# A change to a kernel

A Trainium2 kernel in raw Bass. Each change is traced through the code before it is run; then its result is given, and at the end why.

## The inputs

From the reference program:

~~~python
D_MODEL = 1024
BATCH = 1
SEQ = 256
DEPTH = 1
FOURIER_GROUPS = 4
FOURIER_GROUP_DIM = 128
D_FOURIER = FOURIER_GROUPS * FOURIER_GROUP_DIM
D_CONV = D_MODEL
CONV_WIDTH = 3
N_BRANCHES = 2
D_IN_PROJ = D_FOURIER + 3 * D_CONV + N_BRANCHES * D_MODEL
N_EXPERTS = 16
EC_CAPACITY = 2
D_EXPERT = 2048
N_MOD = 6
RMS_EPS = 1e-6
HEAD_DIM = 64
NSA_HEADS = 8
NSA_KV_GROUPS = 2
NSA_HPG = NSA_HEADS // NSA_KV_GROUPS
NSA_WIDTH = NSA_HEADS * HEAD_DIM
NSA_KV_WIDTH = NSA_KV_GROUPS * HEAD_DIM
CMP_LEN = 32
CMP_STRIDE = 16
CMP_HIDDEN = 2 * HEAD_DIM
SLC_BLOCK = 64
SLC_TOPN = 16
WINDOW = 512
MOBA_HEADS = 8
MOBA_WIDTH = MOBA_HEADS * HEAD_DIM
MOBA_BLOCK = 256
MOBA_TOPK = 3
TOTAL_HEADS = NSA_HEADS + MOBA_HEADS
Q_CHUNK = 32
COL_WIDTHS = (NSA_WIDTH, 6 * NSA_KV_WIDTH, 3 * NSA_HEADS, NSA_WIDTH, 3 * MOBA_WIDTH, MOBA_WIDTH, 2 * D_MODEL)
IN_COLS = NSA_WIDTH + 6 * NSA_KV_WIDTH + 3 * NSA_HEADS + NSA_WIDTH + 3 * MOBA_WIDTH + MOBA_WIDTH + 2 * D_MODEL
DEPTH_3 = 2
def setup_inputs(seed=0):
    out = dict(first_inputs(seed))
    for name, value in second_inputs(seed + 1).items():
        if name != "x":
            out[name + "_2"] = value
    for name, value in third_inputs(seed + 2).items():
        if name != "x":
            out[name + "_3"] = value
    return out
def setup_inputs(seed=0):
    import zlib
    import numpy as np
    out = dict(_drawn_inputs(seed))
    spreads = {}
    factors = {'g_norm_mix': 3.807,
     'b_gate': 8.0,
     'g_norm_moe': 5.534,
     'b_router': 8.0,
     'cmp_pe_k_2': 8.0,
     'na_rpb_3': 6.211,
     'diff_lambda_3': 6.296,
     'diff_subln_3': 2.78,
     'mla_q_norm_3': 8.0,
     'mla_kv_norm_3': 8.0}
    for name, (base, spread) in spreads.items():
        noise = np.random.default_rng([zlib.crc32(name.encode()), seed]).standard_normal(out[name].shape)
        drawn = base * np.exp(spread * noise) if base else spread * noise
        out[name] = __import__('jax').numpy.asarray(drawn.astype(out[name].dtype))
    for name, factor in factors.items():
        out[name] = (out[name] * factor).astype(out[name].dtype)
    return out
~~~

## The kernel

This version passes the check below. Parts that the changes do not touch are left out, as marked.

~~~python
import math
from contextlib import ExitStack
import numpy as np
import concourse.bass as bass
from concourse import mybir
ALU = mybir.AluOpType
ACT = mybir.ActivationFunctionType
AX_X = mybir.AxisListType.X
F32 = mybir.dt.float32
F32R = mybir.dt.float32r
P = 128
T = 256
TT = T // P
D = 1024
KT = D // P
# ... lines 16 to 24 left out
HD = 64
NCMP = (T - 32) // 16 + 1
# ... lines 27 to 33 stand in the diff
NA_SPAN = T // GRID_W
REL = 2 * T
# ... lines 36 to 87 left out
def names(prefix, n):
    return [f"{prefix}{i}" for i in range(n)]
PIECES = (names("ada", 12) + names("n1_", 4) + names("uf", 2) + names("dfta", 4) + names("dftb", 2)
# ... lines 91 to 93 left out
          + names("n3_", 4) + names("qa", 2) + ["kc", "ks", "vs", "kw", "vw", "gnsa", "za0", "hk", "za1", "kcT", "vcn"]
          + names("qb", 2) + names("kb", 2) + names("vb", 2) + names("zb", 2)
# ... lines 96 to 103 stand in the diff
LPN = len(LP)
assert LPN % 4 == 0
UNITS = (names("ada", 12) + names("win", 11) + names("wf", 2) + names("wc", 2) + names("wo", 2))
# ... lines 107 to 109 left out
UAT = {n: i for i, n in enumerate(UNITS)}
U2AT = {n: i for i, n in enumerate(UNITS2)}
L3 = names("win", 6) + names("wo", 2) + names("gu", 11) + names("dn", 6)
# ... lines 113 to 134 stand in the diff
LAST = {UAT[f"ada{i}"]: AT[f"ada{i}"] for i in range(12)}
LAST[UAT["win0"]] = AT["uf1"]
for _i in range(10):
    LAST[UAT[f"win{_i + 1}"]] = AT[("v", "b", "c", "ga", "gb")[_i // 2] + str(2 * (_i % 2) + 1)]
for _n in ("wf", "wc", "wo"):
    for _i in range(2):
        LAST[UAT[f"{_n}{_i}"]] = AT[f"{_n}{2 * _i + 1}"]
# ... lines 142 to 145 left out
CH1 = [(f"uf{h}", UAT["win0"], KT, 512, 256 * h, 256, 0, f"uf{h}") for h in range(2)]
for _b, _n in enumerate(("v", "b", "c", "ga", "gb")):
    CH1 += [(f"{_n}{h}", UAT["win1"] + 2 * _b + h // 2, KT, 512, 256 * (h % 2), 256, 0, f"{_n}{h}") for h in range(4)]
for _n, _k in (("wf", 4), ("wc", KT), ("wo", KT)):
    CH1 += [(f"{_n}{h}", UAT[f"{_n}{h // 2}"], _k, 512, 256 * (h % 2), 256, 0, f"{_n}{h}") for h in range(4)]
CH2 = [(f"qa{h}", U2AT["qa"], KT, 512, 256 * h, 256, 0, f"qa{h}") for h in range(2)]
CH2 += [("kc", U2AT["kv"], KT, 512, 0, 256, 0, "kc"), ("ksvs", U2AT["kv"], KT, 512, 256, 256, 0, "vs"),
        ("kwvw", U2AT["kvwg"], KT, 280, 0, 256, 0, "vw"), ("gnsa", U2AT["kvwg"], KT, 280, 256, 24, 0, "gnsa")]
CH2 += [(f"{n}{h}", U2AT[n], KT, 512, 256 * h, 256, 0, f"{n}{h}") for n in ("za", "qb", "kb", "vb", "zb") for h in range(2)]
CH2 += [(f"m{b}{h}", U2AT[f"mg{2 * (b == 'B') + h // 2}"], KT, 512, 256 * (h % 2), 256, 0, f"m{b}{h}")
        for b in "AB" for h in range(4)]
# ... lines 157 to 166 stand in the diff
assert len(CH3) % 2 == 0
C1AT, C2AT, C3AT = ({c[0]: i for i, c in enumerate(ch)} for ch in (CH1, CH2, CH3))
NSA_JOBS = [(br, h, t) for h in range(8) for br in ("cmp", "slc", "win") for t in range(TT)]
MOBA_JOBS = [("moba", h, t) for h in range(8) for t in range(TT)]
# ... lines 171 to 194 stand in the diff
            return ctx.enter_context(nc.sbuf_tensor(name, [parts, cols], F32))[:, :]
        def sem(name):
            return ctx.enter_context(nc.semaphore(name))
        def dram(name, shape):
            return nc.dram_tensor(name, shape, F32, kind="Internal").ap()
# ... lines 200 to 203 left out
        ring, ring_r = twice("ring", RINGM * SLOT)
        x = sb("x", TT * D).rearrange("p (t d) -> p t d", t=TT)
        xR = ctx.enter_context(nc.sbuf_tensor("xR", [P, 2 * KT * T], F32R))[:, :].rearrange("p (c k t) -> p c k t", c=2, k=KT)
# ... lines 207 to 211 left out
        arena, arena_r = twice("arena", ARENA)
# ... lines 213 to 216 left out
        def R(at, kt, c=2):
            return arena_r[:, at:at + c * kt * T].rearrange("p (c k t) -> p c k t", c=c, k=kt)
# ... lines 219 to 232 left out
        part = uf
# ... lines 234 to 309 left out
        pj = Place(p2.at)
        sbuf = pj(4 * T).rearrange("p (b n) -> p b n", b=4)
        pbuf = pj(2 * T).rearrange("p (b n) -> p b n", b=2)
# ... lines 313 to 315 left out
        qk = p3(12 * T).rearrange("p (k t) -> p k t", k=12)
# ... lines 317 to 322 left out
        cqT = p3(2 * T).rearrange("p (k t) -> p k t", k=2)
        ckvT = p3(T).rearrange("p (k t) -> p k t", k=1)
# ... lines 325 to 331 stand in the diff
        hsq = rp_.rearrange("p (t h n) -> p t h n", t=TT, h=4)
        rk = mt2[:, 512:512 + 4 * TT * 16].rearrange("p (c t n) -> p c t n", c=4, t=TT)
        pbuf3 = p3(2 * T).rearrange("p (b n) -> p b n", b=2)
        act_end = 3 * D + 2 * FT * T
        assert p3.at <= act_end
        p3.at = act_end
# ... lines 338 to 343 stand in the diff
            assert _p[0] <= 512
            return stat[:, _p[0] - n:_p[0]]
# ... lines 346 to 360 left out
        spare = small(NJ3)
# ... lines 362 to 413 left out
        def chunk(blk, c):
            _, n, kt, width, c0, cols, at, _ = (CH1, CH2, CH3)[blk][c]
            lo = (n % RING) * SLOT + at
            w, low = (t[:, lo:lo + kt * width].rearrange("p (k c) -> p k c", k=kt)[:, :, c0:c0 + cols]
                      for t in (ring, ring_r))
            h0 = RING * SLOT + (c % 2) * 2048
            high = ring_r[:, h0:h0 + kt * cols].rearrange("p (k c) -> p k c", k=kt)
            return w, high, low
# ... lines 422 to 429 left out
        def piece(eng, i, l=None):
# ... lines 431 to 434 left out
        def bank_free(eng, i, l=None):
            if i >= 4:
                if l is None:
                    eng.wait_ge(g_free[i % 4], i // 4)
                else:
                    eng.wait_ge(g3_free[i % 4], l * (LPN // 4) + i // 4)
# ... lines 441 to 446 left out
        def G(i):
            return psum[:, i % 4, :]
        def halves(blk, c):
            kt = (CH1, CH2, CH3)[blk][c][2]
            return (slice(0, kt // 2), slice(kt // 2, kt))
        def piece_used(eng, blk, c, l=None):
# ... lines 453 to 470 left out
        class High(Splitter):
            def split(self, c, i):
                blk, l = self.blk, self.l
# ... lines 474 to 483 left out
                w, high, _ = chunk(blk, c)
                k = halves(blk, c)[i]
                nc.scalar.copy(high[:, k, :], w[:, k, :]).then_inc(c_high[blk], 1)
        class Low(Splitter):
            def split(self, c, i):
                blk, l = self.blk, self.l
# ... lines 490 to 492 left out
                self.eng.wait_ge(c_high[blk], base + (2 * c + i + 1))
                nc.vector.tensor_tensor(low[:, k, :], w[:, k, :], high[:, k, :].bitcast(F32),
                                        ALU.subtract).then_inc(c_low[blk], 1)
        def job3(j, l):
            kind, h, c, t = JOBS3[j]
# ... lines 498 to 532 left out
        def _(sp):
# ... lines 534 to 629 left out
            for nm, c0 in (("za", 1304), ("qb", 1816), ("kb", 2328), ("vb", 2840), ("zb", 3352), ("mg0", 3864),
                           ("mg1", 4376), ("mg2", 4888), ("mg3", 5400)):
                w2cols(nm, c0, 512)
# ... lines 633 to 639 left out
            for l in range(LAYERS):
                def unit3(name, *moves):
                    n = L3AT[name]
                    if n < RING and l == 0:
                        prev = max(m for m in LAST2 if m % RING == n)
                        sp.wait_ge(g_ready, LAST2[prev] + 1)
                    else:
                        m, ll = (n - RING, l) if n >= RING else (n + len(L3) - RING, l - 1)
                        if m in LAST3:
                            sp.wait_ge(g3_ready, ll * LPN + LAST3[m] + 1)
                        else:
                            sp.wait_ge(w3_dn, ll * 10 + 2 * (m - L3AT["dn0"]) + 2)
                    for d, src in moves:
                        sp.dma_start(d, src).then_inc(w3_ready[n % RING], 16)
                def dst3(n, kt, c, at=0):
# ... lines 655 to 666 stand in the diff
                    for h in range(8):
                        for t in range(TT):
# ... lines 669 to 671 left out
                unit3("win5", (dst3(L3AT["win5"], KT, 512), kcols(a["w_in_3"], 1536, 512)))
                for i in range(2):
                    unit3(f"wo{i}", (dst3(L3AT[f"wo{i}"], KT, 512), kcols(a["w_o_3"], 512 * i, 512)))
                for i in range(11):
                    n = L3AT[f"gu{i}"]
                    d = dst3(n, KT, 512)
                    unit3(f"gu{i}", (d[:, :, 0:256], kcols(a["w_gate_3"], 256 * i, 256)),
                          (d[:, :, 256:512], kcols(a["w_up_3"], 256 * i, 256)))
                for i in range(6):
                    kt = min(4, FT - 4 * i)
                    unit3(f"dn{i}", (dst3(L3AT[f"dn{i}"], kt, D), kcols(a["w_down_3"], 0, D, 4 * i, kt)))
# ... lines 683 to 686 left out
        def _(pool):
# ... lines 688 to 737 left out
            def roots(dst_, src, widths, sq, ms, need, at):
                pool.wait_ge(sq, need)
                for lo, hi, w in widths:
                    o = nc.gpsimd.tensor_scalar(dst_[:, lo:hi], src[:, lo:hi], 1.0 / w, EPS, ALU.mult, ALU.add)
                    o.then_inc(ms, 1)
                pool.wait_ge(ms, at)
                n = widths[-1][1]
                return nc.gpsimd.tensor_tensor(dst_[:, 0:n], dst_[:, 0:n], halfs[:, 0:n], ALU.pow)
            for l in range(LAYERS):
                roots(rstd, ssq, [(0, 2, D)], n3_sq, n3_ms, l * 4 + 2, l * 2 + 1).then_inc(n3_rstd, 1)
                roots(hrstd, hstat, [(0, 2, 256), (2, 4, P)], h_sq, h_ms, l * 4 + 4, l * 2 + 2).then_inc(h_rstd, 1)
                if l + 1 < LAYERS:
                    pool.wait_ge(k_done, l * NJ3 + 8)
# ... lines 751 to 756 left out
        def _(act):
            def squares(xn, src=x, sq=n_sq, done=None):
                for t in range(TT):
                    if done is not None:
                        act.wait_ge(done, t + 1)
# ... lines 762 to 770 left out
            for u in range(12):
# ... lines 772 to 775 left out
                nc.scalar.copy(part[:, u % 2, :], G(i)).then_inc(g_free[i % 4], 1)
# ... lines 777 to 850 left out
            high.ahead(C2AT["kwvw"])
            take("vw", vw, src=lambda g: two(g[:, 0:2 * P]))
            high.ahead(C2AT["gnsa"])
            take("gnsa", gn, ACT.Sigmoid, src=lambda g: two(g[:, 0:48]))
            high.ahead(C2AT["za0"])
            take("za0", zA[:, :, 0:256], ACT.Silu, src=two)
            take("hk", hk[:, :, 0:2 * NCMP], ACT.Silu, src=lambda g: two(g[:, 0:64])[:, :, 0:2 * NCMP])
            high.ahead(C2AT["za1"])
# ... lines 859 to 867 left out
            def probs_of(j, J, turned, used, probs, base=0, pbuf=pbuf):
# ... lines 869 to 871 left out
                    act.wait_ge(used, base + (j - 1))
# ... lines 873 to 879 stand in the diff
                    exp_of(n, job2(n), j_min, j_exp)
                    continue
                if kind == "split":
                    high.half(*n)
                    continue
# ... lines 885 to 887 left out
                elif n[:2] == "qb":
                    take(n, qbT[:, 2 * h:2 * h + 2, :], scale=-SC, src=two)
                elif n[:2] == "kb":
                    take(n, kbT[:, 2 * h:2 * h + 2, :], src=two)
                elif n[:2] == "vb":
# ... lines 893 to 895 left out
            for j in (NJ2 - 2, NJ2 - 1):
# ... lines 897 to 900 left out
            high.ahead(C2AT["mB3"])
            for q in range(2):
                for nm in ("wa", "wb"):
                    for h in (2 * q, 2 * q + 1):
                        high.ahead(C2AT[f"{nm}{h}"])
            for h in range(4):
                high.ahead(C2AT[f"wo2_{h}"])
# ... lines 908 to 910 left out
            Q = {"qa0": (0, -SC), "ka0": (2, 1.0), "qb0": (4, -((HD // 2) ** -0.5)), "kb0": (6, 1.0), "qc0": (8, -SC),
                 "kc0": (10, 1.0)}
            with act.Fori(0, LAYERS) as l:
                act.wait_ge(x4_done, l + 1)
# ... lines 915 to 921 stand in the diff
                        exp_of(n, job3(n, l), k_min, k_exp, l * NJ3, sbuf3)
                        continue
                    if kind == "split":
                        high.half(*n)
                        continue
                    if n in Q:
                        at, sc = Q[n]
                        take(n, qk[:, at:at + 2, :], scale=sc, src=two, l=l)
                    elif n in ("va0", "vb0", "vc0"):
                        take(n, v3[:, "abc".index(n[1]), :, :], src=two, l=l)
                    elif n == "cq":
                        take(n, cqn, src=two, l=l)
                    elif n == "ckv":
                        take(n, ckvn, src=lambda g: two(g[:, 0:2 * P]), l=l)
                    elif n == "kr":
                        take(n, krn, src=lambda g: two(g[:, 0:64]), l=l)
                        nc.scalar.drain()
                        for t in range(TT):
                            nc.scalar.activation(cqT[:, t, :], cqn[:, t, :], ACT.Square,
                                                 accum_out=hstat[:, t:t + 1]).then_inc(h_sq, 1)
                            nc.scalar.activation(ckvT[:, 0, t * P:t * P + P], ckvn[:, t, :], ACT.Square,
                                                 accum_out=hstat[:, 2 + t:3 + t]).then_inc(h_sq, 1)
                    elif n[:2] == "uq":
# ... lines 945 to 976 left out
        def _(pe):
            def mm(o, l, r, s=True, e=True):
                return nc.tensor.matmul(o, l, r, start=s, stop=e)
            def unit(n):
                pe.wait_ge(w_ready[n % RING], landed(n))
            def ready(o, l):
                return o.then_inc(g_ready if l is None else g3_ready, 1)
            def rows(i, w, kt, c0, width, xs, l=None):
                bank_free(pe, i, l)
                for t in range(TT):
                    for k in range(kt):
                        o = mm(G(i)[:, t * width:(t + 1) * width], xs[:, k, t * P:t * P + P], w[:, k, c0:c0 + width],
                               k == 0, k == kt - 1)
                return ready(o, l)
            def split_ready(blk, name, l):
                c = (C1AT, C2AT, C3AT)[blk][name]
                pe.wait_ge(c_low[blk], (0 if l is None else l * (2 * len(CH3))) + 2 * (c + 1))
                return chunk(blk, c)[1:]
            def product(o, lhs, rhs, first, last):
                (lh, ll), (rh, rl) = lhs, rhs
                mm(o, lh, rh, first, False)
                mm(o, lh, rl, False, False)
                return mm(o, ll, rh, False, last)
# ... lines 1000 to 1029 stand in the diff
                    bank_free(pe, i, l)
                    for m in range(2):
# ... lines 1032 to 1035 left out
                    ready(o, l)
# ... lines 1037 to 1041 left out
            mm(psum[0:8, 7, :], t5tab[0:32, :], t5hot[0:32, :]).then_inc(v_used, 1)
            pe.wait_ge(rel_src, 1)
            pe.wait_ge(c_act, 1)
            def mod_second(u):
                taken(pe, AT[f"ada{u}"])
                if u not in GATE_UNITS:
                    for s in range(4):
                        o = mm(psum[:, 4, 4 * u + s:4 * u + s + 1], part[:, u % 2, s * P:s * P + P], ones[:, 0:1])
                    o.then_inc(mod_mm, 1)
                else:
# ... lines 1052 to 1054 left out
                    mm(psum[:, 6 + r % 2, :], ones, part[:, u % 2, :]).then_inc(mod_mm, 1)
# ... lines 1056 to 1069 left out
            xs = (xR[:, 0], xR[:, 1])
# ... lines 1071 to 1206 left out
            mm(G(i)[:, 0:2 * NCMP], w[:, 0:P], hk[:, 0, 0:2 * NCMP]).then_inc(g_ready, 1)
            i = AT["vcn"]
            bank_free(pe, i)
            for g in range(2):
                o = mm(G(i)[0:NCMP, g * HD:g * HD + HD], hk[:, 1, g * NCMP:g * NCMP + NCMP], w[:, P:P + HD])
            o.then_inc(g_ready, 1)
            def scores(j, J, s_, m_, base=0):
                if j >= 2:
                    pe.wait_ge(m_, base + (j - 1))
                mm(psum[:, 4 + j % 2, 0:sum(J["widths"])], J["q"], J["k"]).then_inc(s_, 1)
            def turn(j, J, x_, p_, t_, base=0, sbuf=sbuf):
# ... lines 1218 to 1221 left out
                for i, w in enumerate(J["widths"]):
# ... lines 1223 to 1226 left out
            def values(j, J, p_, d_, o_, base=0, pbuf=pbuf):
# ... lines 1228 to 1231 left out
                for i, w in enumerate(J["widths"]):
                    o = mm(psum[:, 7, 0:HD], pbuf[0:w, j % 2, i * P:i * P + P], J["v"][i], i == 0, i == n - 1)
# ... lines 1234 to 1240 stand in the diff
                    scores(n, job2(n), j_s, j_min)
                    if n >= 2:
                        turn(n - 2, job2(n - 2), j_exp, j_p, j_t)
# ... lines 1244 to 1251 stand in the diff
            values(NJ - 1, job2(NJ - 1), j_p, j_done, j_o)
            for h in range(4):
                pe.wait_ge(y_done, h // 2 + 1)
                i = AT[f"yt{h}"]
                bank_free(pe, i)
# ... lines 1257 to 1263 left out
            for q in range(2):
                for b, nm in ((0, "wa"), (1, "wb")):
                    for h in (2 * q, 2 * q + 1):
                        cols3(AT[f"{nm}{h}"], 1, f"{nm}{h}", (yR[:, 0], yR[:, 1]), k0=4 * b,
                              first=AT[f"yt{2 * b}"] if h == 0 else None)
            for h in range(4):
                rows3(AT[f"wo2_{h}"], 1, f"wo2_{h}", xs, counted=m_done if h == 0 else None)
            with pe.Fori(0, LAYERS) as l:
                def unit3(n):
                    pe.wait_ge(w3_ready[n % RING], landed3(n, l))
                def W3(n, kt, c, at=0):
                    return slot(n)[:, at:at + kt * c].rearrange("p (k c) -> p k c", k=kt)
                pe.wait_ge(n3_xn, l * 2 + 1)
# ... lines 1277 to 1283 stand in the diff
                            done.add(br)
                            need = {"na": ("qa0", "ka0", "va0"), "diff": ("qb0", "kb0", "vb0"),
                                    "dil": ("qc0", "kc0", "vc0"), "mla": ("qm0", "qm1", "km0", "km1", "ukv0", "ukv1")}[br]
                            taken(pe, *[LAT[m] for m in need], l=l)
                        scores(n, job3(n, l), k_s, k_min, l * NJ3)
                        if n >= 2:
                            turn(n - 2, job3(n - 2, l), k_exp, k_p, k_t, l * NJ3, sbuf3)
# ... lines 1291 to 1302 stand in the diff
                        rows3(i, 2, "ckvkr", xs, l, c0=P, width=32)
                    elif n in ("cqT", "ckvT"):
                        pe.wait_ge(lat_n, l + 1)
                        bank_free(pe, i, l)
                        for m in range(2 if n == "cqT" else 1):
                            for t in range(TT):
                                src = (cqn if n == "cqT" else ckvn)[:, t, m * P:m * P + P]
                                o = nc.tensor.transpose(G(i)[:, m * T + t * P:m * T + t * P + P], src, ident)
                        ready(o, l)
                    elif n[:2] == "uq":
# ... lines 1313 to 1319 stand in the diff
                    elif n[:3] == "ukv":
# ... lines 1321 to 1327 stand in the diff
                        for m in range(2):
                            for t in range(TT):
                                src = (qdn if n[0] == "q" else kcat)[:, t, 2 * int(n[-1]) + m, :]
                                o = nc.tensor.transpose(G(i)[0:96, m * T + t * P:m * T + t * P + P], src, ident)
                        ready(o, l)
                for j in (NJ3 - 2, NJ3 - 1):
                    turn(j, job3(j, l), k_exp, k_p, k_t, l * NJ3, sbuf3)
                    values(j - 1, job3(j - 1, l), k_p, k_done, k_o, l * NJ3, pbuf3)
                values(NJ3 - 1, job3(NJ3 - 1, l), k_p, k_done, k_o, l * NJ3, pbuf3)
                pe.wait_ge(mix_done, l + 1)
                turn_x(LAT["mix0"], mix, l)
                for h in range(4):
                    rows3(LAT[f"wo3_{h}"], 2, f"wo3_{h}", (mixR[:, 0], mixR[:, 1]), l,
                          first=LAT["mix0"] if h == 0 else None)
                pe.wait_ge(n3_xn, l * 2 + 2)
                turn_x(LAT["n5_0"], mix, l)
                for i in range(22):
                    cols3(LAT[f"gu{i}"], 2, f"gu{i}", xs, l, first=LAT["n5_0"] if i == 0 else None)
                for q in range(4):
                    bank_free(pe, LAT[f"down{q}"], l)
                for c in range(FT // 2):
                    wh, wl = split_ready(2, f"dn{c}", l)
                    pe.wait_ge(act_done, l * 11 + (c + 1))
                    for k in range(2):
                        kk = 2 * c + k
                        for q in range(4):
                            ts, hs = slice(q // 2 * P, q // 2 * P + P), slice(512 * (q % 2), 512 * (q % 2) + 512)
# ... lines 1355 to 1361 left out
        def _(dve):
            v = nc.vector
            xs = (xR[:, 0], xR[:, 1])
# ... lines 1365 to 1370 left out
            def modulated(first, A, B, l=None, whole=None):
                for h in range(4):
# ... lines 1373 to 1385 left out
                    o.then_inc((g_free if l is None else g3_free)[i % 4], 1)
# ... lines 1387 to 1468 left out
            for nm, gate in (("wf", gaT), ("wc", gbT)):
                for h in range(4):
# ... lines 1471 to 1477 left out
                    if nm == "wc":
# ... lines 1479 to 1482 left out
                        parts(temp(h), xs, slice(2 * h, 2 * h + 2)).then_inc(z_done, 1)
# ... lines 1484 to 1610 left out
            def least(j, J, s_, t_, m_, base=0, sbuf=sbuf):
# ... lines 1612 to 1621 left out
                elif J["bias"] is None:
# ... lines 1623 to 1628 left out
            def finish(j, J, x_, o_, d_, base=0):
# ... lines 1630 to 1633 left out
                if J["coef"] is not None:
# ... lines 1635 to 1637 left out
                if J["first"]:
                    v.tensor_scalar(J["out"], psum[:, 7, 0:HD], jrec[:, b:b + 1], None, ALU.mult).then_inc(d_, 1)
# ... lines 1640 to 1646 stand in the diff
                        finish(n - 3, job2(n - 3), j_exp, j_o, j_done)
                    if n == len(NSA_JOBS) + 4:
# ... lines 1649 to 1651 left out
                elif kind == "split":
                    low.half(*n)
            for j in range(NJ2 - 3, NJ2):
# ... lines 1655 to 1658 left out
            for h in range(4):
                i = AT[f"yt{h}"]
                piece(dve, i)
                parts(pair(G(i)), (yR[:, 0], yR[:, 1]), slice(2 * h, 2 * h + 2)).then_inc(g_free[i % 4], 1)
            low.ahead(C2AT["mB3"])
            for q in range(2):
                for nm, gate in (("wa", mAT), ("wb", mBT)):
                    for h in (2 * q, 2 * q + 1):
                        i = AT[f"{nm}{h}"]
                        piece(dve, i)
# ... lines 1669 to 1672 left out
                        if nm == "wb":
# ... lines 1674 to 1677 left out
                            parts(temp(h), xs, slice(2 * h, 2 * h + 2)).then_inc(m_done, 1)
# ... lines 1679 to 1708 left out
            with dve.Fori(0, LAYERS) as l:
# ... lines 1710 to 1715 left out
                def normed3(need):
                    dve.wait_ge(n3_rstd, need)
                    for t in range(TT):
                        o = v.tensor_scalar(mix[:, t, :], x[:, t, :], rstd[:, t:t + 1], None, ALU.mult)
# ... lines 1720 to 1722 left out
                for i in range(2):
# ... lines 1724 to 1741 stand in the diff
                        low.half(*n)
                        continue
                    if n == "kr":
                        dve.wait_ge(h_rstd, l + 1)
                        taken(dve, LAT["cq"], LAT["ckv"], l=l)
# ... lines 1747 to 1750 left out
                    elif n in ("cqT", "ckvT"):
                        i = LAT[n]
                        piece(dve, i, l)
                        if n == "cqT":
                            for m in range(2):
                                o = v.tensor_scalar(cqT[:, m, :], G(i)[:, m * T:m * T + T], Bm[:, m:m + 1], None, ALU.mult)
                        else:
                            o = v.tensor_scalar(ckvT[:, 0, :], G(i)[:, 0:T], Bm[:, 2:3], None, ALU.mult)
                        o.then_inc(g3_free[i % 4], 1)
                    elif n == "uq1":
                        taken(dve, LAT["uq0"], LAT["uq1"], l=l)
# ... lines 1762 to 1797 left out
                for i in range(11):
# ... lines 1799 to 1805 left out
                    low.ahead(C3AT[f"gu{2 * i + 1}"])
                for c in range(FT // 2):
                    low.ahead(C3AT[f"dn{c}"])
                for q in range(4):
                    i = LAT[f"down{q}"]
                    piece(dve, i, l)
                    xs = x[:, q // 2, 512 * (q % 2):512 * (q % 2) + 512]
                    v.tensor_tensor(xs, G(i), xs, ALU.add).then_inc(g3_free[i % 4], 1)
# ... lines 1814 to 1819 left out
INPUTS = ["x", "c", "w_ada", "b_ada", "g_norm_mix", "w_in", "b_gate", "w_fourier", "w_conv", "w_conv_out", "w_o",
          "g_norm_moe", "w_router", "b_router", "w_gate_e", "w_up_e", "w_down_e", "g_final", "norm_pre_2", "w_in_2",
          "cmp_pe_k_2", "cmp_w1_k_2", "cmp_w2_k_2", "cmp_pe_v_2", "cmp_w1_v_2", "cmp_w2_v_2", "w_branch_a_2",
          "w_branch_b_2", "w_o_2", "norm_post_2", "attn_norm_3", "w_in_3", "na_rpb_3", "diff_lambda_3",
          "diff_subln_3", "mla_q_norm_3", "w_uq_3", "mla_kv_norm_3", "w_ukv_3", "t5_table_3", "w_o_3", "ffn_norm_3",
          "w_gate_3", "w_up_3", "w_down_3", "final_norm_3"]
# ... lines 1826 to 1832 stand in the diff
    handles = {n: nc.dram_tensor("in_" + n, v.shape, mybir.dt.from_np(v.dtype), kind="ExternalInput").ap()
               for n, v in arrays.items()}
    out = nc.dram_tensor("out", (1, T, D), F32, kind="ExternalOutput").ap()
# ... lines 1836 to 1838 left out
~~~

## The check

Each version is built for the chip and then run in the instruction-level simulator with its race detector on. The run must end, and the outputs must be finite and agree with the reference within bounds. A version can fail by a data race, a semaphore race, a deadlock, NaN or inf, wrong values, a read of memory that it has not written, or a refusal by the build. The simulator fills memory that was never written with NaN and refuses most reads of bytes that still belong to an earlier tile. The race detector takes semaphore waits and drains, with what follows from them, as order. Queue order serves between TensorE's matmuls and transposes, except in the row-tile case below; on another engine it does not order a compute instruction's write after an earlier compute instruction's read, whatever the distance. It also counts as data races, when nothing orders them, two engines on one PSUM bank and 32-partition quadrant, reads included; two matmuls from different row tiles of one tiling mode into one bank and quadrant; and two Pool instructions in which different Q7 cores both read or both write the same 16 partitions, the cores being counted from each operand's start partition. A wait on an engine's compute instruction covers its earlier compute instructions. Most reads of SBUF or PSUM bytes last written under another tensor's name are refused, padding included.

## Change 1, to the kernel above

~~~diff
--- before.py
+++ after.py
@@ -27,7 +27,7 @@
 DFF = ((8 * D + 3 * 256 - 1) // (3 * 256)) * 256
 FT = DFF // P
 LAYERS = 2
-ARENA = 19728
+ARENA = 21800
 GATE_UNITS = (4, 5, 10, 11)
 NDIL = ((128, 1), (512, 4), (2048, 16))
 GRID_W, NA_ROWS, NA_COLS = 64, 8, 16
@@ -96,8 +96,8 @@
           + names("mA", 4) + names("mB", 4) + names("yt", 4)
           + ["wa0", "wa1", "wb0", "wb1", "wa2", "wa3", "wb2", "wb3"] + names("wo2_", 4))
 AT = {n: i for i, n in enumerate(PIECES)}
-LP = (names("n4_", 4) + ["qa0", "ka0", "va0", "qb0", "kb0", "vb0", "vc0", "cq", "ckv", "kr", "qc0", "kc0", "cqT", "ckvT"]
-      + names("uq", 2) + names("ukv", 2) + names("qm", 2) + names("km", 2) + names("mix", 4) + names("wo3_", 4)
+LP = (names("n4_", 4) + ["cq", "ckv", "kr", "qa0", "cqT", "ckvT", "ka0"] + names("uq", 2) + names("ukv", 2) + ["va0"]
+      + names("qm", 2) + names("km", 2) + ["qb0", "kb0", "vb0", "qc0", "kc0", "vc0"] + names("mix", 4) + names("wo3_", 4)
       + names("n5_", 4) + names("gu", 22) + names("down", 4))
 assert len(AT) == len(PIECES)
 LAT = {n: i for i, n in enumerate(LP)}
@@ -113,22 +113,35 @@
 L3AT = {n: i for i, n in enumerate(L3)}
 assert len(L3) % RING == 0
 JOBS3 = ([("na", h, 0, t) for h in range(4) for t in range(TT)]
+         + [("mla", h, 0, t) for h in range(4) for t in range(TT)]
          + [("diff", h, c, t) for h in range(4) for t in range(TT) for c in range(2)]
-         + [("dil", h, 0, t) for h in range(4) for t in range(TT)]
-         + [("mla", h, 0, t) for h in range(4) for t in range(TT)])
+         + [("dil", h, 0, t) for h in range(4) for t in range(TT)])
 NJ3 = len(JOBS3)
-NMLA = 4 * TT
-_first = ["qa0", "ka0", "va0"]
-_rest = ["qb0", "kb0", "vb0", "vc0", "cq", "ckv", "kr", "qc0", "kc0", "cqT", "ckvT", "uq0", "uq1", "ukv0", "ukv1", "qm0", "qm1", "km0", "km1"]
-PLAN3 = [("piece", n) for n in _first]
-for _i, _n in enumerate(_rest):
-    PLAN3.append(("piece", _n))
-    PLAN3 += [("job", j) for j in range((NJ3 - NMLA) * _i // len(_rest), (NJ3 - NMLA) * (_i + 1) // len(_rest))]
-PLAN3 += [("job", j) for j in range(NJ3 - NMLA, NJ3)]
-PARTS3 = {L3AT["win4"]: 3}
+LAST_DIFF = max(j for j, job in enumerate(JOBS3) if job[0] == "diff")
+FIRST_T5 = min(j for j, job in enumerate(JOBS3) if job[0] in ("diff", "dil"))
+def parted(n, count):
+    return [("part", n, r, count) for r in range(count)] + [("piece", n)]
+def woven(pieces, count, jobs):
+    out, done, total = [], 0, len(pieces) * count
+    for i, n in enumerate(pieces):
+        for r in range(count):
+            out.append(("part", n, r, count))
+            if r == count - 1:
+                out.append(("piece", n))
+            upto = len(jobs) * (i * count + r + 1) // total
+            out += [("job", j) for j in jobs[done:upto]]
+            done = upto
+    return out
+PLAN3 = []
+for _n in LP[LAT["cq"]:LAT["qb0"]]:
+    PLAN3 += parted(_n, 1)
+PLAN3 += woven(("qb0", "kb0", "vb0"), 8, range(0, 16))
+PLAN3 += woven(("qc0", "kc0", "vc0"), 8, range(16, 32))
+PLAN3 += [("job", j) for j in range(32, NJ3)]
+PARTS3 = {L3AT["win2"]: 3}
 PARTS3.update({L3AT[f"gu{i}"]: 2 for i in range(11)})
-LAST3 = {L3AT[u]: LAT[p] for u, p in (("win0", "ka0"), ("win1", "qb0"), ("win2", "vb0"), ("win3", "cq"),
-                                      ("win4", "ukv1"), ("win5", "kc0"), ("wo0", "wo3_1"), ("wo1", "wo3_3"),
+LAST3 = {L3AT[u]: LAT[p] for u, p in (("win0", "kr"), ("win1", "ka0"), ("win2", "vc0"), ("win3", "qb0"),
+                                      ("win4", "vb0"), ("win5", "kc0"), ("wo0", "wo3_1"), ("wo1", "wo3_3"),
                                       ("dn5", "down3"))}
 LAST3.update({L3AT[f"gu{i}"]: LAT[f"gu{2 * i + 1}"] for i in range(11)})
 LAM_INIT = [0.8 - 0.6 * math.exp(-0.3 * l) for l in range(LAYERS)]
@@ -157,10 +170,10 @@
 CH2 += [(f"w{b}{2 * q + m}", U2AT[f"ab{q}"], 4, 512, 256 * m, 256, 2048 * (b == "b"), f"w{b}{2 * q + m}")
         for q in range(2) for b in "ab" for m in range(2)]
 CH2 += [(f"wo2_{h}", U2AT[f"wo2_{h // 2}"], KT, 512, 256 * (h % 2), 256, 0, f"wo2_{h}") for h in range(4)]
-CH3 = [(n, i // 2, KT, 512, 256 * (i % 2), 256, 0, n)
-       for i, n in enumerate(("qa0", "ka0", "va0", "qb0", "kb0", "vb0", "vc0", "cq"))]
-CH3 += [("ckvkr", 4, KT, 160, 0, 160, 0, "kr")]
-CH3 += [(n, 5, KT, 512, 256 * i, 256, 0, n) for i, n in enumerate(("qc0", "kc0"))]
+CH3 = [("cq", L3AT["win0"], KT, 416, 0, 256, 0, "cq"), ("ckvkr", L3AT["win0"], KT, 416, 256, 160, 0, "kr")]
+CH3 += [(n, L3AT[("win1", "win3", "win4", "win5")[i // 2]], KT, 512, 256 * (i % 2), 256, 0, n)
+        for i, n in enumerate(("qa0", "ka0", "va0", "qb0", "kb0", "vb0", "qc0", "kc0"))]
+CH3 += [("vc0", L3AT["win2"], KT, 256, 0, 256, 0, "vc0")]
 CH3 += [(f"wo3_{h}", L3AT[f"wo{h // 2}"], KT, 512, 256 * (h % 2), 256, 0, f"wo3_{h}") for h in range(4)]
 CH3 += [(f"gu{i}", L3AT[f"gu{i // 2}"], KT, 512, 256 * (i % 2), 256, 0, f"gu{i}") for i in range(22)]
 CH3 += [(f"dn{i}", L3AT[f"dn{i // 2}"], 2, D, 0, D, 2 * D * (i % 2), f"dn{i}") for i in range(11)]
@@ -171,24 +184,25 @@
 JOBS2 = NSA_JOBS + MOBA_JOBS
 _tail = (names("qb", 2) + names("kb", 2) + names("vb", 2) + names("zb", 2) + names("mA", 4)
          + names("mB", 4))
-PLAN2 = []
 NJ2 = len(JOBS2)
-for _i, _n in enumerate(_tail):
-    PLAN2.append(("piece", _n))
-    PLAN2 += [("job", j) for j in range(len(JOBS2) * _i // len(_tail), len(JOBS2) * (_i + 1) // len(_tail))]
-def with_splits(plan, chunks):
+PLAN2 = woven(_tail, 4, range(NJ2))
+def with_splits(plan, chunks, after):
     last = {c[7]: i for i, c in enumerate(chunks)}
-    own = [n for kind, n in plan if kind == "piece" and n in last]
+    own = [item[1] for item in plan if item[0] == "piece" and item[1] in last]
     full = []
-    for kind, n in plan:
-        if kind == "piece" and n in own[1:]:
-            full += [("split", (last[n] + 1, i)) for i in range(2)]
-        if (kind, n) == ("piece", "cqT"):
+    for item in plan:
+        full.append(item)
+        if item[0] == "part" and item[1] in own[1:]:
+            n, r, count = item[1:]
+            if r == 0:
+                full.append(("split", (last[n] + 1, 0)))
+            if r == min(1, count - 1):
+                full.append(("split", (last[n] + 1, 1)))
+        if item == ("job", after):
             full += [("split", (last[own[-1]] + 2, i)) for i in range(2)]
-        full.append((kind, n))
     return full
-PLAN2 = with_splits(PLAN2, CH2)
-PLAN3 = with_splits(PLAN3, CH3)
+PLAN2 = with_splits(PLAN2, CH2, None)
+PLAN3 = with_splits(PLAN3, CH3, 34)
 def program(nc, a, cst_at, out):
     with ExitStack() as ctx:
         def sb(name, cols, parts=P):
@@ -325,7 +339,6 @@
         qdn = p3(TT * 4 * 96).rearrange("p (t h n) -> p t h n", t=TT, h=4)
         kcat = p3(TT * 4 * 96).rearrange("p (t h n) -> p t h n", t=TT, h=4)
         vd = p3(TT * T).rearrange("p (t n) -> p t n", t=TT)
-        qmT, kmT = qk[:, 0:4, :], qk[:, 4:8, :]
         mix = p3(TT * D).rearrange("p (t d) -> p t d", t=TT)
         rp_ = mt2[:, 0:512]
         rp = rp_.rearrange("p (c t h n) -> p c t h n", c=4, t=TT, h=4)
@@ -338,6 +351,8 @@
         t5b = p3(8 * TT * T).rearrange("p (h t n) -> p h t n", h=8, t=TT)
         pj.at = p3.at
         sbuf3 = pj(4 * T).rearrange("p (b n) -> p b n", b=4)
+        qmT = pj(4 * T).rearrange("p (k t) -> p k t", k=4)
+        kmT = pj(4 * T).rearrange("p (k t) -> p k t", k=4)
         silu = [sbuf3[:, 2 * b:2 * b + 2, :].rearrange("p b n -> p (b n)") for b in range(2)]
         def small(n, _p=[0]):
             _p[0] += n
@@ -655,12 +670,14 @@
                     return slot(n)[:, at:at + kt * c].rearrange("p (k c) -> p k c", k=kt)
                 def kcols(w, c0, n, k0=0, kt=KT):
                     return w[l, k0 * P:(k0 + kt) * P, c0:c0 + n].rearrange("(k p) n -> p k n", p=P)
-                for i, c0 in enumerate((0, 512, 1024, 2048)):
-                    unit3(f"win{i}", (dst3(L3AT[f"win{i}"], KT, 512), kcols(a["w_in_3"], c0, 512)))
-                n = L3AT["win4"]
-                unit3("win4", (dst3(n, KT, 160), kcols(a["w_in_3"], 2560, 160)),
-                      (dst3(n, 2, 384, KT * 160), kcols(a["w_uq_3"], 0, 384, 0, 2)),
-                      (dst3(n, 1, 512, KT * 160 + 768), kcols(a["w_ukv_3"], 0, 512, 0, 1)))
+                unit3("win0", (dst3(L3AT["win0"], KT, 416), kcols(a["w_in_3"], 2304, 416)))
+                unit3("win1", (dst3(L3AT["win1"], KT, 512), kcols(a["w_in_3"], 0, 512)))
+                n = L3AT["win2"]
+                unit3("win2", (dst3(n, KT, 256), kcols(a["w_in_3"], 2048, 256)),
+                      (dst3(n, 2, 384, KT * 256), kcols(a["w_uq_3"], 0, 384, 0, 2)),
+                      (dst3(n, 1, 512, KT * 256 + 768), kcols(a["w_ukv_3"], 0, 512, 0, 1)))
+                for i in (3, 4):
+                    unit3(f"win{i}", (dst3(L3AT[f"win{i}"], KT, 512), kcols(a["w_in_3"], 512 * (i - 2), 512)))
                 if l == 0:
                     sp.wait_ge(x4_done, 1)
                     sp.wait_ge(rel_rep, 16)
@@ -873,7 +890,9 @@
                 w = J["widths"]
                 d = pbuf[0:w[0], b, 0:len(w) * P]
                 nc.scalar.copy(d, psum[0:w[0], 6, 0:len(w) * P]).then_inc(probs, 1)
-            for kind, n in PLAN2:
+            for kind, n, *_ in PLAN2:
+                if kind == "part":
+                    continue
                 if kind == "job":
                     if n >= 2:
                         probs_of(n - 2, job2(n - 2), j_t, j_o, j_p)
@@ -915,7 +934,9 @@
                 squares(mix, sq=n3_sq)
                 high = High(act, 2, l)
                 high.ahead(-1)
-                for kind, n in PLAN3:
+                for kind, n, *_ in PLAN3:
+                    if kind == "part":
+                        continue
                     if kind == "job":
                         if n >= 2:
                             probs_of(n - 2, job3(n - 2, l), k_t, k_o, k_p, l * NJ3, pbuf3)
@@ -1000,30 +1021,35 @@
             def follow(first, k, l):
                 if first is not None and k % 2 == 0:
                     taken(pe, first + k // 2, l=l)
-            def rows3(i, blk, name, xs, l=None, c0=0, width=256, first=None, counted=None):
-                wh, wl = split_ready(blk, name, l)
+            def opened(i, blk, name, l, r):
+                if r > 0:
+                    return chunk(blk, (C1AT, C2AT, C3AT)[blk][name])[1:]
+                w = split_ready(blk, name, l)
+                bank_free(pe, i, l)
+                return w
+            def part_of(n, kt, r, count):
+                steps = [(m, k) for m in range(n) for k in range(kt)]
+                return steps[len(steps) * r // count:len(steps) * (r + 1) // count]
+            def rows3(i, blk, name, xs, l=None, c0=0, width=256, first=None, counted=None, r=0, count=1):
+                wh, wl = opened(i, blk, name, l, r)
                 kt = wh.shape[1]
-                bank_free(pe, i, l)
-                for t in range(TT):
+                for t, k in part_of(TT, kt, r, count):
                     ts = slice(t * P, t * P + P)
-                    for k in range(kt):
-                        follow(first if t == 0 else None, k, l)
-                        if counted is not None and t == 0 and k % 2 == 0:
-                            pe.wait_ge(counted, k // 2 + 1)
-                        o = product(G(i)[:, t * width:(t + 1) * width], (xs[0][:, k, ts], xs[1][:, k, ts]),
-                                    (wh[:, k, c0:c0 + width], wl[:, k, c0:c0 + width]), k == 0, k == kt - 1)
-                return ready(o, l)
-            def cols3(i, blk, name, xs, l=None, c0=0, ms=2, k0=0, first=None):
-                wh, wl = split_ready(blk, name, l)
+                    follow(first if t == 0 else None, k, l)
+                    if counted is not None and t == 0 and k % 2 == 0:
+                        pe.wait_ge(counted, k // 2 + 1)
+                    o = product(G(i)[:, t * width:(t + 1) * width], (xs[0][:, k, ts], xs[1][:, k, ts]),
+                                (wh[:, k, c0:c0 + width], wl[:, k, c0:c0 + width]), k == 0, k == kt - 1)
+                return ready(o, l) if r == count - 1 else o
+            def cols3(i, blk, name, xs, l=None, c0=0, ms=2, k0=0, first=None, r=0, count=1):
+                wh, wl = opened(i, blk, name, l, r)
                 kt = wh.shape[1]
-                bank_free(pe, i, l)
-                for m in range(ms):
+                for m, k in part_of(ms, kt, r, count):
                     cs = slice(c0 + m * P, c0 + m * P + P)
-                    for k in range(kt):
-                        follow(first if m == 0 else None, k, l)
-                        o = product(G(i)[:, m * T:m * T + T], (wh[:, k, cs], wl[:, k, cs]),
-                                    (xs[0][:, k0 + k, :], xs[1][:, k0 + k, :]), k == 0, k == kt - 1)
-                return ready(o, l)
+                    follow(first if m == 0 else None, k, l)
+                    o = product(G(i)[:, m * T:m * T + T], (wh[:, k, cs], wl[:, k, cs]),
+                                (xs[0][:, k0 + k, :], xs[1][:, k0 + k, :]), k == 0, k == kt - 1)
+                return ready(o, l) if r == count - 1 else o
             def turn_x(first, src, l=None):
                 for h in range(4):
                     i = first + h
@@ -1234,7 +1260,7 @@
                 o.then_inc(o_, 1)
             NJ = len(JOBS2)
             taken(pe, *[AT[n] for n in ("qa0", "qa1", "ks", "kw", "vs", "vw", "kcT", "vcn")])
-            for kind, n in PLAN2:
+            for kind, n, *rest in PLAN2:
                 if kind == "job":
                     if n == len(NSA_JOBS):
                         taken(pe, *[AT[m] for m in ("qb0", "qb1", "kb0", "kb1", "vb0", "vb1")])
@@ -1244,8 +1270,9 @@
                     if n >= 3:
                         values(n - 3, job2(n - 3), j_p, j_done, j_o)
                     continue
-                if kind == "piece":
-                    (cols3 if n[0] in "mqk" else rows3)(AT[n], 1, n, xs)
+                if kind == "part":
+                    r, count = rest
+                    (cols3 if n[0] in "mqk" else rows3)(AT[n], 1, n, xs, r=r, count=count)
             for j in (NJ - 2, NJ - 1):
                 turn(j, job2(j), j_exp, j_p, j_t)
                 values(j - 1, job2(j - 1), j_p, j_done, j_o)
@@ -1277,7 +1304,7 @@
                 turn_x(LAT["n4_0"], mix, l)
                 win = ("qa0", "ka0", "va0", "qb0", "kb0", "vb0", "qc0", "kc0", "vc0", "cq")
                 done = set()
-                for kind, n in PLAN3:
+                for kind, n, *rest in PLAN3:
                     if kind == "job":
                         br = JOBS3[n][0]
                         if br not in done:
@@ -1291,12 +1318,12 @@
                         if n >= 3:
                             values(n - 3, job3(n - 3, l), k_p, k_done, k_o, l * NJ3, pbuf3)
                         continue
-                    if kind == "split":
+                    if kind != "part":
                         continue
-                    i = LAT[n]
+                    i, (r, count) = LAT[n], rest
                     if n in win:
-                        (rows3 if n[0] == "v" or n == "cq" else cols3)(i, 2, n, xs, l,
-                                                                       first=LAT["n4_0"] if n == "qa0" else None)
+                        (rows3 if n[0] == "v" or n == "cq" else cols3)(i, 2, n, xs, l, r=r, count=count,
+                                                                       first=LAT["n4_0"] if n == "cq" else None)
                     elif n == "ckv":
                         rows3(i, 2, "ckvkr", xs, l, width=P)
                     elif n == "kr":
@@ -1313,7 +1340,7 @@
                         t = int(n[-1])
                         taken(pe, LAT["cqT"], l=l)
                         bank_free(pe, i, l)
-                        w = W3(4, 2, 384, KT * 160)
+                        w = W3(2, 2, 384, KT * 256)
                         for k in range(2):
                             o = mm(G(i)[:, 0:384], cqT[:, k, t * P:t * P + P], w[:, k, :], k == 0, k == 1)
                         ready(o, l)
@@ -1321,7 +1348,7 @@
                         t = int(n[-1])
                         taken(pe, LAT["ckvT"], l=l)
                         bank_free(pe, i, l)
-                        ready(mm(G(i), ckvT[:, 0, t * P:t * P + P], W3(4, 1, 512, KT * 160 + 768)[:, 0, :]), l)
+                        ready(mm(G(i), ckvT[:, 0, t * P:t * P + P], W3(2, 1, 512, KT * 256 + 768)[:, 0, :]), l)
                     else:
                         pe.wait_ge(rope_q if n[0] == "q" else rope_k, l + 1)
                         bank_free(pe, i, l)
@@ -1640,7 +1667,7 @@
                 else:
                     v.scalar_tensor_tensor(J["out"], psum[:, 7, 0:HD], jrec[:, b:b + 1], J["out"],
                                            ALU.mult, ALU.add).then_inc(d_, 1)
-            for kind, n in PLAN2:
+            for kind, n, *_ in PLAN2:
                 if kind == "job":
                     least(n, job2(n), j_s, j_t, j_min)
                     if n >= 3:
@@ -1724,18 +1751,20 @@
                     low.half(0, i)
                 modulated(LAT["n4_0"], Am, None, l)
                 low.ahead(-1)
-                for kind, n in PLAN3:
+                for kind, n, *_ in PLAN3:
+                    if kind == "part":
+                        continue
                     if kind == "job":
-                        if n == 8:
+                        if n == FIRST_T5:
                             dve.wait_ge(in_t5, 16 * 16)
                         if n == 0:
                             biases(l)
                         least(n, job3(n, l), k_s, k_t, k_min, l * NJ3, sbuf3)
                         if n >= 3:
                             finish(n - 3, job3(n - 3, l), k_exp, k_o, k_done, l * NJ3)
-                        if n == 28:
+                        if n == LAST_DIFF + 4:
                             head_squares()
-                        elif n == 31:
+                        elif n == LAST_DIFF + 7:
                             head_norms(l)
                         continue
                     if kind == "split":
@@ -1826,7 +1855,7 @@
 def kernel(**inputs):
     import concourse.bacc as bacc
     from concourse.bass_utils import run_bass_kernel_spmd
-    nc = bacc.Bacc("TRN2", target_bir_lowering=False, num_devices=1)
+    nc = bacc.Bacc("TRN2", target_bir_lowering=False, num_devices=1, dynamic_dma_scratch_size=8192)
     kept, cst_at, dft, moe, rel = build_constants()
     arrays = {n: np.ascontiguousarray(inputs[n]) for n in INPUTS}
     arrays.update(c_kept=kept, c_dft=dft, c_moe=moe, c_rel=rel)
~~~

### Trace

1. Hunks, in order.
   - `ARENA` 19728 to 21800 words.
   - `LP` is reordered (G banks by `LAT % 4`, `g3_ready`, `g3_free`).
   - `JOBS3` puts mla second. `PLAN3` is rebuilt from `parted` and `woven`. `PARTS3` and `LAST3` are rewritten.
   - `CH3` is re-sliced over win0..win5.
   - `PLAN2` and `with_splits` now carry "part" items.
   - `qmT`, `kmT` leave `qk` for new words after `sbuf3`.
   - The SP loads of win0..win4 change; uq and ukv weights move from win4 to win2.
   - The ACT, PE and DVE loops learn "part"; `rows3` and `cols3` get `r, count`.
   - PE reads `W3(2, ...)` in place of `W3(4, ...)`.
   - DVE job numbers become `FIRST_T5`, `LAST_DIFF + 4`, `LAST_DIFF + 7`.
   - The Bacc call gets `dynamic_dma_scratch_size=8192`.

2. Is `LPN` still a multiple of 4, with pieces issued in `LP` order? Count: 4 + 7 + 4 + 1 + 4 + 6 + 4 + 4 + 4 + 22 + 4 = 64. `PLAN3` first runs `LP[LAT["cq"]:LAT["qb0"]]`, which is cq 4, ckv 5, kr 6, qa0 7, cqT 8, ckvT 9, ka0 10, uq0 11, uq1 12, ukv0 13, ukv1 14, va0 15, qm0..km1 16..19. Then come qb0 20, kb0 21, vb0 22, qc0 23, kc0 24, vc0 25. This is the same order, so `bank_free` on `i // 4` holds.

3. `CH3`: cq 0, ckvkr 1, qa0 2, ka0 3, va0 4, qb0 5, kb0 6, vb0 7, qc0 8, kc0 9, vc0 10, wo3 11..14, gu 15..36, dn 37..47. That is 48 chunks, even. Do the columns match? win0 starts at 2304 with 416 columns (cq 256, ckv 128, kr 32). win1 starts at 0, win2 at 2048 with 256, win3 at 512, win4 at 1024, win5 at 1536. Each name keeps its former columns: va0 at 512, qb0 at 768, kb0 at 1024, vb0 at 1280.

4. Splits. The pieces owning chunks are cq, kr, qa0, ka0, va0, qb0, kb0, vb0, qc0, kc0, vc0. The part of kr triggers split 2, qa0 3, ka0 4, va0 5, qb0 6, kc0 10, vc0 11, and `("job", 34)` gives 12. Chunks 0 and 1 come from `low.half(0, i)` and `low.ahead(-1)`. The sequence is gapless, and for count 1 `min(1, 0)` puts both halves after part 0. In `PLAN2` each count is 4, so r = 0 and r = 1 carry the halves; `after` None matches no job. This closes.

5. Parts. For qb0, kt = 8, m = 2: 16 steps over 8 parts, two steps each. `opened` waits only for r = 0; later parts are on the same engine and bank. `ready` fires for r == 7. The piece item comes after the last part, so ACT's take waits for a value PE reaches without needing it. Jobs use banks 4 to 7, so an open group in banks 0..3 is not disturbed.

6. Ring reuse. The length of `L3` is 6 + 2 + 11 + 6 = 25, and `assert len(L3) % RING == 0` with win5 following kr fits RING 5. win5 takes slot 0 after kr (last ckvkr reader), wo0 takes slot 1 after ka0, wo1 takes slot 2 after vc0, gu0 slot 3 after qb0, gu1 slot 4 after vb0, gu2 slot 0 after kc0. The uq and ukv reads precede vc0 on PE, so no early overwrite. Split 11 needs wo0, which waits only on ka0. No cycle is seen.

7. win2 layout: 8·256 = 2048 words, then 2·384 = 768, then 512, total 3328, inside the 4096 that a full 8·512 unit needs. Three moves match `PARTS3[win2] = 3`.

8. Who orders these three DMAs before the uq matmuls? The branch reads `taken(pe, LAT["cqT"], l=l)`, `bank_free(pe, i, l)`, `w = W3(2, 2, 384, KT * 256)`, then `mm(...)`. `W3` only views `slot(n)`. The wait helper, `def unit3(n): pe.wait_ge(w3_ready[n % RING], landed3(n, l))`, is called nowhere in PE's layer loop from its definition up to the down products; that stretch is printed with no gap.

9. Before the change, the order came indirectly. ckvkr was a chunk of unit 4, with uq and ukv in the same unit. `split_ready` for it waits on `c_low`, DVE's low half waits on `c_high`, and ACT's half has to have its unit landed, with all three moves of slot 4. kr preceded uq0, so PE's read was covered.

10. After the change, what has PE waited on at uq0? Chunks 0 and 1 (win0, slot 0), then chunks 2 and 3 (win1, slot 1): `c_low` reaches l·96 + 8. The only chunk in win2 is vc0, index 10, whose split sits at the part of kc0, among jobs 16..31. Split 4 at ka0 concerns va0 in win3, slot 3, another semaphore.

11. Could another wait cover slot 2? SP waits `g_ready` or `w3_dn` before issuing win2, and issues win3 and win4 afterwards without waiting for win2's completion. Could win3's arrival prove win2's? The Trainium skill's DMA page says completion is not FIFO per issuing engine and that only the full completion semaphore proves landing. taken(cqT) leads back to DVE, the hrstd roots and ACT's squares, all on win0 data. The omitted body of the Splitter waits is not printed, but its chunks before uq0 lie in slots 0, 1 and 3. The jobs begin later. Nothing printed closes this.

12. The same occurs at ukv0: `W3(2, 1, 512, KT * 256 + 768)` after `taken(ckvT)` only. On layer 1 win2 is reloaded after a dn unit, again with no PE wait on `w3_ready[2]`. The bytes may often have landed in time, but the DMA write and PE read remain unordered, which the race detector reports.

13. Other places. `qmT` and `kmT` need 2048 more words against 2072 added; the total with the smaller scratch cannot be formed, since many tensors are unprinted. The T5 wait moves to job 16, the first diff job. head_squares at n = 35 follows `finish(31)` at n = 34; head_norms at 38 is below 40. Pool's `k_done` of l·40 + 8 still marks the end of na. These close, or hang on unseen lines without suspicion.

14. Forecast: the one firm fault is the lost order between the win2 DMAs (uq and ukv weights) and PE's reads at uq0..ukv1. It is first met at uq0 of layer 0, on every schedule as far as ordering goes. The expected result is a data race in SBUF.

Verdict before the run: it fails with a data race (chance of passing: 14 in 100).

### Result

The version failed with a data race.

~~~text
RaceCondition: Single-core race (core 0)
READ(ring) without proper synchronization with prior op WRITE(ring) that updates w3_ready2 to 32, but this READ only waited on w3_ready2 >= 0. The prior op is SDMA packets on HWDGE queue of SP (qSPDynamicHW) engines 0,1,2,3,4,5,6,7,8,9,10,11,12,13,14,15 (#271 on engine 0).
Prior Instruction I-322 :  SP DMACopy out=[dt.float32@ring_set+10240:[[24576, 128], [384, 2], [1, 384]]] in=[dt.float32@in_w_uq_3_set:[[384, 128], [49152, 2], [1, 384]]] queue=qSPDynamicHW mode=Copy oob_is_err=True cce_op=AluOpType.bypass single_packet=False ant_dge_precooked=True  update:S[w3_ready2]+=16
Current Instruction I-6887 :  PE Matmult wait:S[g3_free3]>=R[PE_tmp_6820] out=[dt.float32@psum_set+1536:[[4096, 128], [1, 384]]] in=[dt.float32@ring_set+10240:[[24576, 128], [1, 384]], dt.float32@arena_set+8512:[[21800, 128], [1, 128]]] start_tensor_calc=True stop_tensor_calc=False tile_size=(128, 128) tile_position=(0, 0) 
~~~

## Trying a fix

Steps 8 to 10 found it. I-322 is the w_uq_3 move of win2, raising w3_ready2 to 32; I-6887 is PE's uq0 matmul on W3(2, 2, 384, KT * 256), having waited for 0. PE must await win2's landing; ukv follows on the same engine, so one place serves.

~~~diff
--- before.py
+++ after.py
@@ -1341,4 +1341,5 @@
                         taken(pe, LAT["cqT"], l=l)
                         bank_free(pe, i, l)
+                        unit3(L3AT["win2"])
                         w = W3(2, 2, 384, KT * 256)
                         for k in range(2):
~~~

PE's own wait for the landed count of win2 orders all three moves before uq0, uq1 and, by its place before them, ukv0 and ukv1, in both layers. SP issues win2 without needing any of these pieces, so no cycle arises. wo1, the next unit of slot 2, waits for vc0, which follows the wait. The risks are the left-out body of landed3, which likely counts PARTS3, and a second fault in the new job order that this race hid. Chance of passing: 80 in 100.

The patched version passed the check.

The pass confirms that PE's wait on slot 2's count orders the win2 moves before the uq and ukv reads in both layers; the patched version was not run on a chip. The patch cures the fault and keeps the whole change. It gives up only PE's freedom to run uq0 before the other two moves of win2, `vc0`'s columns and the ukv weights, have landed. The ukv branch has no wait of its own on slot 2 and relies on `LP` order. That `landed3` counts all three moves rests on a left-out body and is borne out only by the pass.

## Why change 1 failed

The rule comes from the Trainium skill's DMA page: a DMA's data is known to have landed once its full completion count has arrived, and completion is not first in, first out per issuing engine. The arrivals that PE had followed by uq0, those of win0 and win1, belong to moves issued before win2 and show nothing of it.

Before the change, uq and ukv shared unit 4 with `ckvkr`, whose `split_ready` likely supplied the order through ACT's wait for the unit, in a left-out line.

On a chip PE could therefore read stale weights (not run).

The trace in hindsight. The forecast was right. Steps 8 to 11 decided it and hold. The recounts agree: `LPN` 64, 48 chunks, 25 units, 3328 words in slot 2, and job numbers 16, 35 and 38. Step 9's landed wait and step 11's Splitter bodies rest on left-out lines; the message settles that no wait on slot 2 reached PE. Step 12's ukv reads and layer 1 have the same cause and are covered in the patched version. Its pass also settles step 13's open doubts, arena space and job numbers, for the simulator.

To carry over. When weights read directly from a ring slot move to another unit, check which wait on that slot's DMA semaphore reaches the reader, since the old order may have come only from a neighbouring chunk in the same unit.
